# A change to a kernel

A Trainium2 kernel in Tile for eight cores. Each change is traced through the code before it is run; then its result is given, and at the end why.

## The inputs

From the reference program:

~~~python
D_MODEL = 1024
BATCH = 1
SEQ = 128
DEPTH = 1
DEC_BATCH = 1
DEC_SEQ = 512
PAST_LEN = 128
GRID_W = 64
N_HEADS = 6
HEAD_DIM = 64
V_DIM = 2 * HEAD_DIM
ATTN_QK_WIDTH = N_HEADS * 2 * HEAD_DIM
ATTN_V_WIDTH = N_HEADS * V_DIM
N_FOURIER_GROUPS = 4
FOURIER_GROUP_DIM = 64
FOURIER_WIDTH = N_FOURIER_GROUPS * FOURIER_GROUP_DIM
IN_WIDTH = 2 * ATTN_QK_WIDTH + ATTN_V_WIDTH + FOURIER_WIDTH + 2 * D_MODEL
N_EXPERTS = 16
CAPACITY_FACTOR = 2
D_FF = 2816
ROPE_THETA = 10000.0
Q_BLOCK = 128
EPS = 1e-6
SUBLN_EPS = 1e-5
N_MOD = 6
kernel_name = 'hybrid_diffusion_diffattn_fnet_ec'
_drawn_inputs = setup_float32
def setup_float32(seed: int = 0) -> dict:
    key = jax.random.key(0)
    ks = jax.random.split(key, 32)
    f32 = jnp.float32
    nrm = lambda k, shape, s: jax.random.normal(k, shape, f32) * s
    return {
        'x_prompt': nrm(ks[0], (BATCH, SEQ, D_MODEL), 1.0),
        'x_sample': nrm(ks[1], (DEC_BATCH, DEC_SEQ, D_MODEL), 1.0),
        'c': nrm(ks[2], (DEC_BATCH, D_MODEL), 1.0),
        'cache_k': nrm(ks[3], (DEC_BATCH, DEPTH, N_HEADS, PAST_LEN, 2 * HEAD_DIM), 1.0),
        'cache_v': nrm(ks[4], (DEC_BATCH, DEPTH, N_HEADS, PAST_LEN, V_DIM), 1.0),
        'c_ctx': nrm(ks[5], (D_MODEL,), 1.0),
        'w_mod': nrm(ks[6], (DEPTH, D_MODEL, N_MOD * D_MODEL), 0.5 * D_MODEL ** -0.5),
        'b_mod': nrm(ks[7], (DEPTH, N_MOD * D_MODEL), 0.02),
        'g_pre_mix': 1.0 + nrm(ks[8], (DEPTH, D_MODEL), 0.02),
        'g_post_mix': 1.0 + nrm(ks[9], (DEPTH, D_MODEL), 0.02),
        'g_pre_ffn': 1.0 + nrm(ks[10], (DEPTH, D_MODEL), 0.02),
        'g_post_ffn': 1.0 + nrm(ks[11], (DEPTH, D_MODEL), 0.02),
        'w_in': nrm(ks[12], (DEPTH, D_MODEL, IN_WIDTH), D_MODEL ** -0.5),
        'lam_q1': nrm(ks[13], (DEPTH, HEAD_DIM), 0.1),
        'lam_k1': nrm(ks[14], (DEPTH, HEAD_DIM), 0.1),
        'lam_q2': nrm(ks[15], (DEPTH, HEAD_DIM), 0.1),
        'lam_k2': nrm(ks[16], (DEPTH, HEAD_DIM), 0.1),
        'g_subln': 1.0 + nrm(ks[17], (DEPTH, V_DIM), 0.02),
        'w_proj_attn': nrm(ks[18], (DEPTH, ATTN_V_WIDTH, D_MODEL), ATTN_V_WIDTH ** -0.5),
        'w_proj_fourier': nrm(ks[19], (DEPTH, FOURIER_WIDTH, D_MODEL), FOURIER_WIDTH ** -0.5),
        'w_out': nrm(ks[20], (DEPTH, D_MODEL, D_MODEL), D_MODEL ** -0.5),
        'w_router': nrm(ks[21], (DEPTH, D_MODEL, N_EXPERTS), D_MODEL ** -0.5),
        'w_gate': nrm(ks[22], (DEPTH, N_EXPERTS, D_MODEL, D_FF), D_MODEL ** -0.5),
        'w_up': nrm(ks[23], (DEPTH, N_EXPERTS, D_MODEL, D_FF), D_MODEL ** -0.5),
        'w_down': nrm(ks[24], (DEPTH, N_EXPERTS, D_FF, D_MODEL), D_FF ** -0.5),
    }
def setup_float32(seed=0):
    import zlib
    import numpy as np
    out = dict(_drawn_inputs(seed))
    spreads = {}
    factors = {'g_post_ffn': 8.0, 'lam_k1': 2.902, 'lam_k2': 2.874, 'g_subln': 3.295}
    for name, (base, spread) in spreads.items():
        noise = np.random.default_rng([zlib.crc32(name.encode()), seed]).standard_normal(out[name].shape)
        drawn = base * np.exp(spread * noise) if base else spread * noise
        out[name] = __import__('jax').numpy.asarray(drawn.astype(out[name].dtype))
    for name, factor in factors.items():
        out[name] = (out[name] * factor).astype(out[name].dtype)
    return out
def setup_inputs():
    return {k: jnp.asarray(v).astype(jnp.bfloat16) for k, v in setup_float32(0).items()}
~~~

## The kernel

This version passes the check below. Parts that the changes do not touch are left out, as marked.

~~~python
import numpy as np
import concourse.bass as bass
from concourse import mybir
C8 = ("core_a", "core_b", "hbm")
F32 = mybir.dt.float32
BF = mybir.dt.bfloat16
ACT = mybir.ActivationFunctionType
ALU = mybir.AluOpType
AX = mybir.AxisListType
GROUPS = [list(range(8))]
NF = 2816
def input_shard_spec():
    e = (None, C8, None, None)
    return {"w_gate": e, "w_up": e, "w_down": e, "w_mod": (None, None, C8), "b_mod": (None, C8)}
def _tables():
    import ml_dtypes
    bf = ml_dtypes.bfloat16
    p = np.arange(128)
    ident = np.eye(128)
    swap = np.zeros((128, 128))
    for dst in range(128):
        i = dst % 32
        if i < 16:
# ... lines 24 to 36 stand in the diff
    d64 = np.concatenate([np.kron(np.eye(2), np.cos(a64)) * sc, np.kron(np.eye(2), -np.sin(a64)) * sc], 1)
    tt = (4 * np.arange(128)[None, :] + np.arange(4)[:, None]).reshape(-1)
    ang = 2 * np.pi * ((p[:, None] * tt[None, :]) % 512) / 512
    f = np.concatenate([np.cos(ang), np.sin(ang), -np.cos(ang), d64], 1)
# ... lines 41 to 57 stand in the diff
        return T.matmul(out, lhsT, rhs, start=start, stop=stop, skip_group_check=True)
    def hl(hi, lo, src, eng=None):
        S.copy(hi, src)
        V.tensor_tensor(lo, src, hi, ALU.subtract)
    wg, wu, wd = ins["w_gate"], ins["w_up"], ins["w_down"]
    last_w = []
    def wdma(out, in_):
        i = SY.dma_start(out=out, in_=in_)
# ... lines 66 to 69 left out
        last_w.append(i)
        return i
    import contextlib
    st = contextlib.ExitStack()
    with st:
        keep = st.enter_context(tc.sbuf_pool(name="keep", bufs=1))
        psum_st = contextlib.ExitStack()
        psum = psum_st.enter_context(tc.psum_pool(name="psum", bufs=1))
        big = st.enter_context(tc.sbuf_pool(name="big", bufs=1))
        KB = 1024
        class Zone:
            def __init__(self, lo, hi):
                self.pos, self.hi = int((lo - 26) * KB), int((hi - 26) * KB)
            def tile(self, shape, dt, name, bufs=1):
                n = int(np.prod(shape[1:])) * (4 if dt == F32 else 2)
                n = (n + 31) // 32 * 32
                off = self.pos
                self.pos += n * bufs
                assert self.pos <= self.hi, (name, self.pos, self.hi)
                if bufs == 1:
                    return big.tile(shape, dt, name=name, offset=off)
                return lambda i: big.tile(shape, dt, name=f"{name}{i}", offset=off + (i % bufs) * n)
        nbank = [0]
        def bank(name, dt=F32, b=None):
            if b is None:
# ... lines 95 to 101 stand in the diff
        order = []
        for e in range(2):
            for u in range(11):
                order += [(e, 0, u), (e, 1, u)]
            order += [(e, 2, u) for u in range(11)]
        def free_zone(lo, hi):
            a = lo
            while a + 4 <= hi + 1e-6:
                slots.append(int((a - 26) * KB))
                a += 4
        def load(n):
            for _ in range(n):
                i = loaded[0]
                if i >= len(order):
                    return
                e, wch, u = order[i]
                t = big.tile([128, 2048], BF, name=f"w{i}", offset=slots[i] if i < NS else slots[i - NS])
                if wch == 2:
                    v = t[:].rearrange("p (a d) -> p a d", a=2)
                    wdma(v, wd[0, e, u * 256:(u + 1) * 256, :].rearrange("(p a) d -> p a d", a=2))
                else:
                    v = t[:].rearrange("p (k f) -> p k f", k=8)
                    w = wg if wch == 0 else wu
                    wdma(v, w[0, e, :, u * 256:(u + 1) * 256].rearrange("(k p) f -> p k f", p=128))
# ... lines 126 to 137 stand in the diff
        mall = keep.tile([128, 48, 2], F32, name="mall")
        a1x = keep.tile([128, 8, 80], F32, name="a1x")
        a2x = keep.tile([128, 8, 80], F32, name="a2x")
        g2x = keep.tile([128, 8, 80], F32, name="g2x")
        s2x = keep.tile([128, 8, 80], F32, name="s2x")
# ... lines 143 to 152 stand in the diff
        four = Zone(131, 171)
        wpo = Zone(171, 203)
        gpay = mix.tile([128, 8, 2, 80], F32, name="gpay")
# ... lines 156 to 163 stand in the diff
        SY.dma_start(out=vrc[0:8, :], in_=ins["c"][0].rearrange("(k p) -> k p", p=128))
        SY.dma_start(out=vrc[16:22, :], in_=ins["b_mod"][0].rearrange("(k p) -> k p", p=128))
        S.dma_start(out=vrc[8:16, :], in_=ins["c_ctx"].rearrange("(k p) -> k p", p=128))
        wm = xpool.tile([128, 8, 768], BF, name="wm")
        wmsrc = ins["w_mod"][0].rearrange("(k p) f -> p k f", p=128)
        SY.dma_start(out=wm[:, 0:4], in_=wmsrc[:, 0:4])
        S.dma_start(out=wm[:, 4:8], in_=wmsrc[:, 4:8])
        xt = xpool.tile([128, 5, 1024], BF, name="xt")
        xsrc = ins["x_sample"][0].rearrange("(i p) d -> p i d", p=128)
        SY.dma_start(out=xt[:, 0:2], in_=xsrc[:, 0:2])
        SY.dma_start(out=xt[:, 2:4], in_=xsrc[:, 2:4])
        SY.dma_start(out=xt[:, 4], in_=ins["x_prompt"][0])
        G.memset(idb[:], 0.0)
        G.affine_select(idb[:], idb[:], [[-1, 128]], ALU.not_equal, 1.0, base=0, channel_multiplier=1)
# ... lines 178 to 181 left out
        G.dma_start(out=vrow[38:39, :], in_=ins["g_subln"][0:1, :])
# ... lines 183 to 185 left out
        win = hpool.tile([128, 5, 8, 128], BF, name="win")
# ... lines 187 to 209 left out
        mready = V.scalar_tensor_tensor(mloc[:], mloc[:], 0.5, cnd[:, 16:22].unsqueeze(2).broadcast_to([128, 6, 2]), ALU.mult, ALU.add)
        with tc.collective(replica_groups=GROUPS, shared_outs=[mall[:]], sems=1) as cc:
            cc.remote_dma_broadcast_einops(
                mall[:].rearrange("p (r c) s -> p r (c s)", r=8), mloc[:].rearrange("p c s -> p (c s)"), remote_sem=cc.sems[0], repeat="R p f -> S p R f"
            )
            cc.wait_inc(cc.sems[0], 16, acquire=[mall[:]])
# ... lines 216 to 219 left out
        after(win_load(1, 768), mready)
        win_load(2, 1536)
        ck = mix.tile([128, 128], BF, name="ck")
# ... lines 223 to 230 stand in the diff
        vhi = att.tile([128, 6, 128], BF, name="vhi")
        vlo = att.tile([128, 6, 128], BF, name="vlo")
        cb = four.tile([128, 2, 1792], BF, name="cb")
        SY.dma_start(out=cb[:], in_=d_cb[:, :].rearrange("p (a f) -> p a f", a=2))
        lamr = mix.tile([128, 4, 64], BF, name="lamr")
        for j, nm in enumerate(["lam_q1", "lam_k1", "lam_q2", "lam_k2"]):
            G.dma_start(out=lamr[:, j, :], in_=ins[nm][0:1, :].broadcast_to([128, 64]))
        wpa = wpo.tile([128, 6, 1024], BF, name="wpa")
        wpf = wpo.tile([128, 2, 1024], BF, name="wpf")
        wo = wpo.tile([128, 8, 1024], BF, name="wo")
        SY.dma_start(out=wpa[:], in_=ins["w_proj_attn"][0].rearrange("(k p) f -> p k f", p=128))
        SY.dma_start(out=wpf[:], in_=ins["w_proj_fourier"][0].rearrange("(k p) f -> p k f", p=128))
        SY.dma_start(out=wo[:], in_=ins["w_out"][0].rearrange("(k p) f -> p k f", p=128))
        xo = mix.tile([80, 1024], BF, name="xo")
# ... lines 245 to 250 stand in the diff
            return mall[:, 8 * i:8 * i + 8, :]
        def gv(j):
            return vT[:, 8 * j:8 * j + 8]
# ... lines 254 to 256 left out
        for i in range(5):
            pb = bank("pxt", BF, 4 + i % 4)
            for k in range(8):
                T.transpose(pb[:, k * 128:(k + 1) * 128], xt[:, i, k * 128:(k + 1) * 128], idb[:])
            V.tensor_copy(xT[:, :, i * 128:(i + 1) * 128], pb[:].rearrange("p (a b) -> p a b", a=8))
            S.activation(junk[:], xt[:, i], ACT.Square, accum_out=ss[:, i:i + 1])
        pv2 = bank("pv2", BF, 1)
# ... lines 264 to 284 left out
        khi = att.tile([128, 768], BF, name="khi")
# ... lines 286 to 337 left out
        SY.dma_start(out=vhi[:, 0, :], in_=ins["cache_v"][0, 0, bass.ds(head, 1)].rearrange("o t d -> (o t) d"))
# ... lines 339 to 342 left out
        def gate_mm(j, b0, b1, k0, k1):
            gb[j] = b0, b1
            for k in range(k0, k1):
                for hx in (hhi, hlo):
                    f = k == 0 and hx is hhi
                    l = k == 7 and hx is hlo
                    mm(b0, win[:, 3 + j, k], hx[:, k, 0:512], f, l)
                    mm(b1[:, 0:128], win[:, 3 + j, k], hx[:, k, 512:640], f, l)
                    if hx is hhi:
                        mm(b1[:, 128:132], win[:, 3 + j, k], shm[:, k].rearrange("p s h -> p (s h)"), False, k == 7)
        def gate_fin(j):
            ge = gef_
            b0, b1 = gb[j]
            V.reduce_sum(zb[:, 3 + j], b1[:, 128:132].rearrange("p (s h) -> p s h", s=2), axis=AX.X)
            V.tensor_scalar(zb[:, 3 + j], zb[:, 3 + j], 0.5, None, ALU.mult)
            V.tensor_tensor(ge[:, 0:512], b0, rstb[:, 0:512], ALU.mult)
            V.tensor_tensor(ge[:, 512:640], b1[:, 0:128], rstb[:, 512:640], ALU.mult)
            S.activation(gpay[:, :, j, 0:64], ge[:, 0:512].rearrange("p (s t) -> p s t", s=8), ACT.Tanh, scale=0.5, bias=zb[:, 3 + j, 0:1])
            S.activation(gpay[:, :, j, 64:80], ge[:, 512:640].rearrange("p (s t) -> p s t", s=8), ACT.Tanh, scale=0.5, bias=zb[:, 3 + j, 1:2])
        V.reduce_sum(zb[:, 0:3], bsh[:, 0:12].rearrange("p (j s h) -> p j s h", j=3, s=2), axis=AX.X)
        for j, src in enumerate((bq, bk)):
# ... lines 364 to 393 left out
        pfn = att.tile([128, 2, 640], F32, name="p", bufs=2)
        mxf = att.tile([128, 12], F32, name="mx", bufs=5)
        ahf = att.tile([128, 640], BF, name="ah", bufs=2)
        alf = att.tile([128, 640], BF, name="al", bufs=2)
        sqf = att.tile([128, 128], F32, name="sq", bufs=2)
        on = att.tile([128, 5, 128], F32, name="on")
        gate_fin(0)
        psum_st.close()
        att_st = contextlib.ExitStack()
        apsum = att_st.enter_context(tc.psum_pool(name="apsum", bufs=1))
        pts, mxs, sbk, ptb, ahs = {}, {}, {}, {}, {}
        def nkeys(qi):
            return 128 if qi == 4 else 640
        def s_mm(qi):
            qs = slice(qi * 128, qi * 128 + 128)
            sbk[qi] = bs = [apsum.tile([128, 1024], F32, name="bs", tag=f"s{c}") for c in range(2)]
            mxs[qi] = mxf(qi)
            for c in range(2):
                rr = slice(64 * c, 64 * c + 64)
                b, kk = (bs[c][:, 384:512], slice(640, 768)) if qi == 4 else (bs[c][:, 512:1024], slice(128, 640))
                mm(b, qhi[rr, qs], khi[rr, kk], True, False)
                if qi < 4:
                    o = bs[c][:, 384:512]
                    mm(o, qhi[rr, qs], khi[rr, 0:128], True, False)
                    mm(o, qlo[rr, qs], khi[rr, 0:128], False, True)
                mm(b, qlo[rr, qs], khi[rr, kk], False, False)
                mm(b, qhi[rr, qs], klo[rr, kk], False, True)
        def s_max(qi):
            mx, bs, nk = mxs[qi], sbk[qi], nkeys(qi)
# ... lines 423 to 432 stand in the diff
            V.reciprocal(mx[:, 10:12], mx[:, 8:10])
            V.scalar_tensor_tensor(mx[:, 9:10], mx[:, 11:12], lam[:, 2:3], mx[:, 8:9], ALU.mult, ALU.mult)
            V.scalar_tensor_tensor(p[:, 0, 0:nk], p[:, 1, 0:nk], mx[:, 9:10], p[:, 0, 0:nk], ALU.mult, ALU.add)
        def a_tr(qi):
            p, nt = pts[qi], nkeys(qi) // 128
# ... lines 438 to 444 stand in the diff
        def a_lo(qi):
            ah, al = ahs[qi]
            nk = nkeys(qi)
            V.tensor_tensor(al[:, 0:nk], ptb[qi][:, 0:nk], ah[:, 0:nk], ALU.subtract)
        pos = {}
        def a_av(qi):
            ah, al = ahs[qi]
            po = pos[qi] = apsum.tile([128, 512], F32, name="po", tag="po")
            seq = []
            for t in range(nkeys(qi) // 128):
                vt = 5 if qi == 4 else t
                a = slice(t * 128, (t + 1) * 128)
                seq.append((ah[:, a], vhi[:, vt]))
                if vt > 0:
                    seq.append((ah[:, a], vlo[:, vt]))
                seq.append((al[:, a], vhi[:, vt]))
# ... lines 461 to 467 stand in the diff
        def a_fin(qi):
            mx = mxs[qi]
            V.tensor_scalar(on[:, qi], pos[qi][:, 0:128], mx[:, 10:11], mx[:, 1:2], ALU.mult, ALU.mult)
# ... lines 471 to 473 left out
        def dmm(out, terms):
            seq = []
            for idx, toff, r in terms:
                rh = cb[:, 0, 0:1536].rearrange("p (a t) -> p a t", a=3)[:, toff:toff + 2, r * 128:(r + 1) * 128]
                rl = cb[:, 1, 0:1536].rearrange("p (a t) -> p a t", a=3)[:, toff:toff + 2, r * 128:(r + 1) * 128]
                h_, l_ = (vhi[:, 5], vlo[:, 5]) if idx == 5 else (bh[:, idx], bl[:, idx])
# ... lines 480 to 495 left out
        def fft_b(r):
            terms = [[(0, 0, 0)], [(2, 0, 1), (4, 1, 1)], [(1, 0, 2)], [(2, 0, 3), (3, 1, 3)], [(5, 0, 0)]][r]
            o = apsum.tile([128, 512], F32, name="pf", tag="pf")[:, 0:256].rearrange("p (a u) -> p a u", a=2)
# ... lines 499 to 506 left out
            return lambda: V.scalar_tensor_tensor(dstl, o, w, dsth, ALU.mult, ALU.subtract)
        def fft_c(t0, n):
            o = apsum.tile([128, 512], F32, name="pf", tag="pf")[:, 0:n]
            sl = slice(t0, t0 + n)
            seq = []
            for a in range(2):
                cs = slice(1536 + a * 128, 1536 + a * 128 + 128)
                seq += [(cb[:, 0, cs], xh[:, a, sl]), (cb[:, 1, cs], xh[:, a, sl]), (cb[:, 0, cs], xl[:, a, sl])]
            for m, (l, r) in enumerate(seq):
# ... lines 516 to 530 stand in the diff
                f = pieces.pop(0)()
                if f is not None:
                    late.append(f)
        late = []
# ... lines 535 to 573 stand in the diff
            V.scalar_tensor_tensor(pay[:, sl], pt[:, 0:n * 128], gsub[:], fmm[:, sl], ALU.mult, ALU.add)
        for sl, d0, w in ((slice(0, 512), 0, 64), (slice(512, 640), 64, 16)):
# ... lines 576 to 606 stand in the diff
            T.transpose(pxo[:, k * 80:(k + 1) * 80], xo[:, k * 128:(k + 1) * 128], idb[0:80, 0:80])
        V.tensor_copy(xTo[:], pxo[:, 0:640].rearrange("p (k t) -> p k t", k=8))
        tb = keep.tile([128, 8, 2, 3], F32, name="tb")
        V.tensor_tensor(tb[:, :, :, 0], mod(2), gv(1).unsqueeze(2).broadcast_to([128, 8, 2]), ALU.mult)
        V.tensor_tensor(tb[:, :, :, 1], mod(5), gv(3).unsqueeze(2).broadcast_to([128, 8, 2]), ALU.mult)
        V.tensor_scalar(tb[:, :, :, 2], mod(4), 1.0, None, ALU.add)
# ... lines 613 to 632 stand in the diff
                dt_ = hf * 4 + d4
                ds_ = slice(dt_ * 128, dt_ * 128 + 128)
                o = slice(d4 * 80, d4 * 80 + 80)
                for e in range(6):
                    for a in range(2):
                        mm(pa[:, o], wpa[:, e, ds_], orec[:, e, a], e == 0 and a == 0, e == 5 and a == 1)
# ... lines 639 to 782 stand in the diff
        ye = [fp.tile([80, 1024], BF, name=f"ye{e}") for e in range(2)]
        hidf = fp.tile([128, 22, 80], BF, name="hid", bufs=2)
        sgf = fp.tile([128, 480], F32, name="sg", bufs=2)
        groups = [(0, 6), (6, 12), (12, 18), (18, 22)]
        nsg = 0
        for e in range(2):
            hid = hidf(e)
            for j0, j1 in groups:
                n = (j1 - j0) * 80
                bg, bu = bank("bg"), bank("bu")
# ... lines 793 to 824 left out
        with tc.collective(replica_groups=GROUPS, shared_outs=[cr[:]], sems=1) as cc:
            cc.remote_dma_broadcast_einops(cr[:], cp[:].rearrange("p s k t -> p s (k t)"), remote_sem=cc.sems[0], rearrange="R p S f -> S p R f")
            cc.wait_inc(cc.sems[0], 16, acquire=[cr[:]])
        y2 = fp.tile([128, 8, 80], F32, name="y2")
        y2q = fp.tile([128, 8, 80], F32, name="y2q")
        for hf in range(2):
# ... lines 831 to 833 left out
            h4 = slice(hf * 4, hf * 4 + 4)
# ... lines 835 to 846 left out
        for hf in range(2):
            ph = bank("phf")
# ... lines 849 to 852 left out
        with tc.collective(replica_groups=GROUPS, shared_outs=[fin[:]], sems=1) as cc:
            cc.remote_dma_broadcast_einops(fin[:], fr[:], remote_sem=cc.sems[0], repeat="R p f -> S p R f")
            cc.wait_inc(cc.sems[0], 16, acquire=[fin[:]])
        SY.dma_start(out=outs[1][0].rearrange("(r p) d -> p r d", r=8), in_=fin[0:64])
        S.dma_start(out=outs[0][0].rearrange("(r p) d -> p r d", r=8), in_=fin[64:80])
~~~

## The check

Each version is built for the chip and then run in the instruction-level simulator with its race detector on. The run must end, and the outputs must be finite and agree with the reference within bounds. A version can fail by a data race, a semaphore race, a deadlock, NaN or inf, wrong values, a read of memory that it has not written, or a refusal by the build. The simulator fills memory that was never written with NaN and refuses most reads of bytes that still belong to an earlier tile. Tile gives a tile its slot at its first write; tiles of one tag take their slots in the order in which the code first writes them, while other ready work may be reordered; a deadlock over slots is found when the kernel is built.

## Change 1, to the kernel above

~~~diff
--- before.py
+++ after.py
@@ -24,13 +24,11 @@
             swap[dst + 16, dst] = -1.0
         else:
             swap[dst - 16, dst] = 1.0
-    i2 = np.zeros((128, 64))
-    i2[p, p % 64] = 1.0
     fr = 10000.0 ** (-(p % 16) / 16.0)
     isrow = (p % 64) < 32
     t = np.arange(512)
     ar = fr[:, None] * np.where(isrow[:, None], (t // 64)[None, :], (t % 64)[None, :])
-    consta = np.concatenate([ident, swap, i2, np.cos(ar), np.sin(ar)], 1).astype(np.float32)
+    consta = np.concatenate([swap, np.cos(ar), np.sin(ar)], 1).astype(np.float32)
     q = np.arange(64)
     a64 = 2 * np.pi * ((q[:, None] * q[None, :]) % 64) / 64
     sc = 1.0 / np.sqrt(512 * 64)
@@ -41,17 +39,23 @@
     fh = f.astype(np.float32).astype(bf)
     fl = (f - fh.astype(np.float64)).astype(bf)
     constb = np.concatenate([fh, fl], 1)
+    rr = p // 16
+    wl = rr[None, :] > rr[:, None]
+    wm_ = p[None, :] >= p[:, None]
+    wn = rr[None, :] >= rr[:, None]
+    win = (np.concatenate([wl, wl, wl, wm_, wn, wn, wn], 1) * 1e-37).astype(bf)
     msk = np.zeros((8, 128, 2), np.float32)
     msk[:6, :, 0] = 1.0
     msk[6:, :, 1] = 1.0
-    return consta, constb, msk
+    return consta, constb, msk, win
 def kernel(tc, ins, outs):
     nc = tc.nc
     V, S, G, T, SY = nc.vector, nc.scalar, nc.gpsimd, nc.tensor, nc.sync
-    consta, constb, msk = _tables()
+    consta, constb, msk, winc = _tables()
     d_ca = nc.inline_tensor(consta, name="consta")
     d_cb = nc.inline_tensor(constb, name="constb")
     d_msk = nc.inline_tensor(msk, name="mskt")
+    d_win = nc.inline_tensor(winc, name="winc")
     pid = SY.partition_id()
     head = pid % 6
     def mm(out, lhsT, rhs, start, stop):
@@ -95,7 +99,7 @@
                 b = nbank[0] % 8
                 nbank[0] += 1
             return psum.tile([128, 512 if dt == F32 else 1024], dt, name=name, tag=f"ps{b}")
-        NS = 39
+        NS = 38
         slots = []
         loaded = [0]
         units = {}
@@ -126,12 +130,10 @@
                 units[e, wch, u] = v
                 loaded[0] += 1
         ident = keep.tile([128, 128], F32, name="identf")
-        i2 = keep.tile([128, 64], F32, name="i2")
         idb = keep.tile([128, 128], BF, name="idb")
         ones = keep.tile([128, 128], F32, name="ones")
-        bd = keep.tile([128, 128], F32, name="bd")
-        win_t = keep.tile([128, 960], BF, name="wint")
-        winp = keep.tile([128, 128], BF, name="winp")
+        wint = keep.tile([128, 896], BF, name="wint")
+        dum = keep.tile([128, 1], F32, name="dum")
         iota = keep.tile([128, 64], F32, name="iota")
         msks = keep.tile([128, 2], F32, name="msks")
         vT = keep.tile([128, 64], F32, name="vT")
@@ -143,10 +145,9 @@
         xTo = keep.tile([128, 8, 80], F32, name="xTo")
         epsb = keep.tile([128, 1], F32, name="epsb")
         wr = keep.tile([128, 8, 16], BF, name="wr")
-        wrf = keep.tile([128, 8, 16], F32, name="wrf")
         lam = keep.tile([128, 4], F32, name="lam")
         nhalf = keep.tile([128, 5], F32, name="nhalf")
-        mix = Zone(26, 49)
+        mix = Zone(26, 44.375)
         hpool = Zone(49, 89)
         xpool = Zone(99, 131)
         att = Zone(99, 131)
@@ -156,8 +157,9 @@
         grec = mix.tile([128, 8, 2, 80], F32, name="grec")
         opay = mix.tile([128, 8, 2, 80], BF, name="opay")
         orec = mix.tile([128, 8, 2, 80], BF, name="orec")
-        kvp = mix.tile([128, 2, 128], BF, name="kvp")
-        kvr = mix.tile([128, 8, 2, 128], BF, name="kvr")
+        kvz = Zone(44.375, 49)
+        kvp = kvz.tile([128, 2, 128], BF, name="kvp")
+        kvr = kvz.tile([128, 8, 2, 128], BF, name="kvr")
         man_st = contextlib.ExitStack()
         man_st.enter_context(tc.manual_schedule(engines={mybir.EngineType.PE, mybir.EngineType.DVE, mybir.EngineType.Activation, mybir.EngineType.SP}))
         vrc = keep.tile([22, 128], BF, name="vrc")
@@ -223,8 +225,8 @@
         SY.dma_start(out=ck[:], in_=ins["cache_k"][0, 0, bass.ds(head, 1)].rearrange("o t d -> (o t) d"))
         ca = four.tile([128, consta.shape[1]], F32, name="ca")
         SY.dma_start(out=ca[:], in_=d_ca[:, :])
-        swap = ca[:, 128:256]
-        rCf, rSf = ca[:, 320:832], ca[:, 832:1344]
+        swap = ca[:, 0:128]
+        rCf, rSf = ca[:, 128:640], ca[:, 640:1152]
         win_load(3, 2560)
         win_load(4, 3584)
         SY.dma_start(out=msks[:], in_=d_msk[bass.ds(pid, 1)].rearrange("o p t -> (o p) t"))
@@ -245,6 +247,7 @@
         SY.dma_start(out=xo[0:64], in_=ins["x_sample"][0, bass.ds(pid * 64, 64)])
         SY.dma_start(out=xo[64:80], in_=ins["x_prompt"][0, bass.ds(pid * 16, 16)])
         SY.dma_start(out=wr[:], in_=ins["w_router"][0].rearrange("(k p) e -> p k e", p=128))
+        SY.dma_start(out=wint[:], in_=d_win[:, :])
         free_zone(89, 99)
         load(2)
         def mod(i):
@@ -423,10 +426,12 @@
             for c in range(2):
                 V.reduce_max(mx[:, c:c + 1], bs[c][:, 384:384 + nk], axis=AX.X)
                 V.tensor_scalar(mx[:, 4 + c:5 + c], mx[:, c:c + 1], -0.125, None, ALU.mult)
-        def s_exp(qi):
+        def s_exp(qi, c):
             mx, bs, nk = mxs[qi], sbk[qi], nkeys(qi)
-            p = pts[qi] = pfn(qi)
-            for c in range(2):
+            if c == 0:
+                pts[qi] = pfn(pos_[qi])
+            p = pts[qi]
+            if True:
                 S.activation(p[:, c, 0:nk], bs[c][:, 384:384 + nk], ACT.Exp, scale=0.125, bias=mx[:, 4 + c:5 + c], accum_out=mx[:, 8 + c:9 + c])
         def s_mix(qi):
             mx, p, nk = mxs[qi], pts[qi], nkeys(qi)
@@ -438,7 +443,7 @@
             pt = ptb[qi] = apsum.tile([128, 1024], F32, name="pt", tag="pt")
             for t in range(nt):
                 T.transpose(pt[:, t * 128:(t + 1) * 128], p[:, 0, t * 128:(t + 1) * 128], ident[:])
-            ahs[qi] = ahf(qi), alf(qi)
+            ahs[qi] = ahf(pos_[qi]), alf(pos_[qi])
         def a_hi(qi):
             nk = nkeys(qi)
             S.copy(ahs[qi][0][:, 0:nk], ptb[qi][:, 0:nk])
@@ -461,7 +466,7 @@
             for n, (l, r) in enumerate(seq):
                 mm(po[:, 0:128], l, r, n == 0, n == len(seq) - 1)
             mx = mxs[qi]
-            sq = sqf(qi)
+            sq = sqf(pos_[qi])
             S.activation(sq[:], po[:, 0:128], ACT.Square, scale=mx[:, 10:11], accum_out=mx[:, 0:1])
             G.tensor_scalar(mx[:, 1:2], mx[:, 0:1], 1.0 / 128, 1e-5, ALU.mult, ALU.add)
             G.tensor_tensor(mx[:, 1:2], mx[:, 1:2], nhalf[:, 0:1], ALU.pow)
@@ -516,15 +521,14 @@
                 mm(o, l, r, m == 0, m == 5)
             S.activation(fmm[:, sl], o, ACT.Copy, scale=msks[:, 1:2])
         fft_a()
+        seq_ = [0, 4, 1, 2, 3]
+        pos_ = {q: n for n, q in enumerate(seq_)}
         s_mm(0)
         s_max(0)
-        s_exp(0)
-        gt = apsum.tile([128, 1024], F32, name="gt", tag="pt")
-        gate_mm(1, gt[:, 0:512], gt[:, 512:1024], 0, 5)
-        s_mm(1)
-        gate_mm(1, gt[:, 0:512], gt[:, 512:1024], 5, 8)
+        s_exp(0, 0)
+        s_exp(0, 1)
+        s_mm(4)
         s_mix(0)
-        gate_fin(1)
         pieces = [lambda r=r: fft_b(r) for r in range(5)] + [lambda a=a: fft_c(*a) for a in ((0, 256), (256, 256), (512, 128))]
         def piece():
             if pieces:
@@ -535,39 +539,43 @@
         def flush():
             while late:
                 late.pop(0)()
-        for i in range(5):
-            if i < 4:
-                s_max(i + 1)
-                s_exp(i + 1)
+        for n, i in enumerate(seq_):
+            nx = seq_[n + 1] if n < 4 else None
+            if nx is not None:
+                s_max(nx)
+                s_exp(nx, 0)
             flush()
             a_tr(i)
-            if 0 < i < 4:
+            a_hi(i)
+            if nx is not None:
+                s_exp(nx, 1)
+            a_lo(i)
+            if n < 4:
                 piece()
-            if i < 3:
-                s_mm(i + 2)
-            a_hi(i)
-            a_lo(i)
-            if i > 0:
-                a_fin(i - 1)
+            if n < 3:
+                s_mm(seq_[n + 2])
+            if n == 4:
+                gate_mm(1, gt[:, 0:512], gt[:, 512:1024], 3, 5)
+            a_av(i)
+            if n > 0:
+                a_fin(seq_[n - 1])
             flush()
-            if i < 4:
-                s_mix(i + 1)
-            a_av(i)
-            piece()
+            if nx is not None:
+                s_mix(nx)
+            if n < 4:
+                piece()
+            if n == 3:
+                gt = apsum.tile([128, 1024], F32, name="gt", tag="s0")
+                gate_mm(1, gt[:, 0:512], gt[:, 512:1024], 0, 3)
+        gate_mm(1, gt[:, 0:512], gt[:, 512:1024], 5, 8)
         flush()
-        a_fin(4)
-        att_st.close()
-        psum = st.enter_context(tc.psum_pool(name="psum2", bufs=1))
-        pk = bank("pk", BF, 1)
-        T.transpose(pk[:, 0:128], khi[:, 640:768], idb[:])
-        S.copy(kvp[:, 0], pk[:, 0:128])
-        G.tensor_copy(kvp[:, 1], vhi[:, 5])
+        a_fin(seq_[4])
         free_zone(49, 89)
         gsub = keep.tile([128, 1], F32, name="gsub")
         V.tensor_scalar(gsub[:], vT[:, 38:39], 1.0 - (0.8 - 0.6 * float(np.exp(0.0))), msks[:, 0:1], ALU.mult, ALU.mult)
         pay = four.tile([128, 640], F32, name="pay")
         for i0, n in ((0, 4), (4, 1)):
-            pt = bank("pot", F32, 6 + i0 // 4)
+            pt = apsum.tile([128, 1024], F32, name="pot", tag="pt") if n == 4 else apsum.tile([128, 512], F32, name="pot", tag="pf")
             for i in range(n):
                 T.transpose(pt[:, i * 128:(i + 1) * 128], on[:, i0 + i], ident[:])
             sl = slice(i0 * 128, (i0 + n) * 128)
@@ -576,31 +584,25 @@
             hi = opay[:, :, 0, d0:d0 + w]
             lo = opay[:, :, 1, d0:d0 + w]
             hl(hi, lo, pay[:, sl].rearrange("p (s t) -> p s t", s=8))
-        with tc.collective(replica_groups=GROUPS, shared_outs=[grec[:], orec[:], kvr[:]], sems=3) as cc:
+        gate_fin(1)
+        S.activation(dum[:], ones[:, 0:1], ACT.Sqrt)
+        att_st.close()
+        psum = st.enter_context(tc.psum_pool(name="psum2", bufs=1))
+        pk = psum.tile([128, 1024], BF, name="pk", tag="ps1")
+        T.transpose(pk[:, 0:128], khi[:, 640:768], idb[:])
+        S.copy(kvp[:, 0], pk[:, 0:128])
+        G.tensor_copy(kvp[:, 1], vhi[:, 5])
+        with tc.collective(replica_groups=GROUPS, shared_outs=[grec[:], orec[:]], sems=2) as cc:
             cc.remote_dma_broadcast_einops(
                 grec[:].rearrange("p s a t -> p s (a t)"), gpay[:].rearrange("p s a t -> p s (a t)"), remote_sem=cc.sems[0], rearrange="R p S f -> S p R f"
             )
             cc.wait_inc(cc.sems[0], 16, acquire=[grec[:]])
             cc.remote_dma_broadcast_einops(
-                kvr[:].rearrange("p s a t -> p s (a t)"), kvp[:].rearrange("p a t -> p (a t)"), remote_sem=cc.sems[1], repeat="R p f -> S p R f"
+                orec[:].rearrange("p s a t -> p s (a t)"), opay[:].rearrange("p s a t -> p s (a t)"), remote_sem=cc.sems[1], rearrange="R p S f -> S p R f"
             )
-            cc.wait_inc(cc.sems[1], 16, acquire=[kvr[:]])
-            cc.remote_dma_broadcast_einops(
-                orec[:].rearrange("p s a t -> p s (a t)"), opay[:].rearrange("p s a t -> p s (a t)"), remote_sem=cc.sems[2], rearrange="R p S f -> S p R f"
-            )
-            cc.wait_inc(cc.sems[2], 16, acquire=[orec[:]])
-        G.memset(bd[:], 0.0)
-        G.memset(bd[0:64, 0:64], 1.0)
-        G.memset(bd[64:128, 64:128], 1.0)
+            cc.wait_inc(cc.sems[1], 16, acquire=[orec[:]])
         G.memset(epsb[:], 1e-6)
-        G.memset(win_t[:], 1e-37)
-        for hh in range(2):
-            G.affine_select(win_t[64 * hh:64 * hh + 64, :], win_t[64 * hh:64 * hh + 64, :], [[1, 960]], ALU.is_ge, 0.0, base=-448, channel_multiplier=-1)
-        G.memset(winp[:], 1e-37)
-        G.affine_select(winp[:], winp[:], [[1, 128]], ALU.is_ge, 0.0, base=0, channel_multiplier=-1)
         G.iota(iota[:], [[1, 64]], base=0, channel_multiplier=0, allow_small_or_imprecise_dtypes=True)
-        G.tensor_copy(wrf[:], wr[:])
-        G.tensor_copy(i2[:], ca[:, 256:320])
         man_st.close()
         pxo = bank("pxo", BF)
         for k in range(8):
@@ -613,20 +615,17 @@
         V.tensor_tensor(tb[:, :, :, 2], tb[:, :, :, 2], gv(2).unsqueeze(2).broadcast_to([128, 8, 2]), ALU.mult)
         for s, sl in ((0, slice(0, 64)), (1, slice(64, 80))):
             w = sl.stop - sl.start
-            for dst, src in ((a1x, tb[:, :, s, 0]), (a2x, tb[:, :, s, 1]), (g2x, tb[:, :, s, 2]), (s2x, mod(3)[:, :, s])):
+            for dst, src in ((a1x, tb[:, :, s, 0]), (g2x, tb[:, :, s, 2]), (s2x, mod(3)[:, :, s]), (a2x, tb[:, :, s, 1])):
                 G.tensor_copy(dst[:, :, sl], src.unsqueeze(2).broadcast_to([128, 8, w]))
-        for h in range(6):
-            SY.dma_start(out=outs[2][0, 0, h], in_=kvr[:, h, 0])
-            SY.dma_start(out=outs[3][0, 0, h], in_=kvr[:, h, 1])
         free_zone(131, 171)
         free_zone(115, 131)
         load(24)
         tok = Zone(99, 115)
         tok2 = Zone(171, 204)
         mgh = tok.tile([128, 8, 80], BF, name="mgh")
-        taf = tok.tile([128, 4, 80], F32, name="ta", bufs=1)
-        tff = tok.tile([128, 4, 80], F32, name="tf", bufs=1)
         mgl = tok.tile([128, 8, 80], BF, name="mgl")
+        ta = tok.tile([128, 4, 80], F32, name="ta")
+        tf = tok.tile([128, 4, 80], F32, name="tf")
         for hf in range(2):
             pa, pf = bank("pa"), bank("pfb")
             for d4 in range(4):
@@ -639,144 +638,137 @@
                 for e in range(2):
                     for a in range(2):
                         mm(pf[:, o], wpf[:, e, ds_], orec[:, 6 + e, a], e == 0 and a == 0, e == 1 and a == 1)
-            ta, tf = taf, tff
             h4 = slice(hf * 4, hf * 4 + 4)
             V.scalar_tensor_tensor(ta[:], grec[:, h4, 0], 1.0, pa[:, 0:320].rearrange("p (k t) -> p k t", k=4), ALU.add, ALU.mult)
             V.scalar_tensor_tensor(tf[:], grec[:, h4, 1], 1.0, pf[:, 0:320].rearrange("p (k t) -> p k t", k=4), ALU.add, ALU.mult)
             V.tensor_tensor(ta[:], ta[:], tf[:], ALU.add)
             S.activation(mgh[:, h4], ta[:], ACT.Copy, scale=0.5)
             V.scalar_tensor_tensor(mgl[:, h4], ta[:], 0.5, mgh[:, h4], ALU.mult, ALU.subtract)
-        yT = tok.tile([128, 8, 80], F32, name="yT")
+        ya = tok.tile([128, 8, 80], F32, name="ya")
         ysq = tok.tile([128, 8, 80], F32, name="ysq")
-        for hf in range(2):
-            py = bank("py")
-            for e4 in range(4):
-                es = slice((hf * 4 + e4) * 128, (hf * 4 + e4 + 1) * 128)
-                o = slice(e4 * 80, e4 * 80 + 80)
-                for k in range(8):
-                    mm(py[:, o], wo[:, k, es], mgh[:, k], k == 0, False)
-                    mm(py[:, o], wo[:, k, es], mgl[:, k], False, k == 7)
-            h4 = slice(hf * 4, hf * 4 + 4)
-            v = py[:, 0:320].rearrange("p (k t) -> p k t", k=4)
-            S.activation(ysq[:, h4], v, ACT.Square)
-            V.tensor_copy(yT[:, h4], v)
-        def norm_rstd(sqt, name):
+        pys = [bank("py"), bank("py")]
+        for k in range(8):
+            for e in range(8):
+                o = pys[e // 4][:, (e % 4) * 80:(e % 4) * 80 + 80]
+                mm(o, wo[:, k, e * 128:(e + 1) * 128], mgh[:, k], k == 0 and e % 4 == 0, False)
+                mm(o, wo[:, k, e * 128:(e + 1) * 128], mgl[:, k], False, k == 7)
+        def tt2(out, in0, in1, op):
+            V.tensor_tensor(out[:, 0:5], in0[:, 0:5], in1[:, 0:5], op)
+            G.tensor_tensor(out[:, 5:8], in0[:, 5:8], in1[:, 5:8], op)
+        def norm_rstd(name):
             b = bank("pn")
             for k in range(8):
-                mm(b[:, 0:80], ones[:], sqt[:, k], k == 0, k == 7)
+                mm(b[:, 0:80], ones[:], ysq[:, k], k == 0, k == 7)
             r = tok.tile([128, 80], F32, name=name)
             S.activation(r[:], b[:, 0:80], ACT.Sqrt, scale=1.0 / 1024, bias=epsb[:])
             V.reciprocal(r[:], r[:])
             return r[:].unsqueeze(1).broadcast_to([128, 8, 80])
+        for hf in range(2):
+            h4 = slice(hf * 4, hf * 4 + 4)
+            v = pys[hf][:, 0:320].rearrange("p (k t) -> p k t", k=4)
+            S.activation(ysq[:, h4], v, ACT.Square)
+            V.tensor_tensor(ya[:, h4], v, a1x[:, h4], ALU.mult)
+        r1 = norm_rstd("r1")
         x1 = keep.tile([128, 8, 80], F32, name="x1")
-        r1 = norm_rstd(ysq, "r1")
-        V.tensor_tensor(yT[:], yT[:], r1, ALU.mult)
-        V.tensor_tensor(yT[:], yT[:], a1x[:], ALU.mult)
-        V.tensor_tensor(x1[:], xTo[:], yT[:], ALU.add)
-        S.activation(ysq[:], x1[:], ACT.Square)
-        r2 = norm_rstd(ysq, "r2")
-        h2 = tok.tile([128, 8, 80], F32, name="h2")
-        V.tensor_tensor(h2[:], x1[:], r2, ALU.mult)
-        V.tensor_tensor(h2[:], h2[:], g2x[:], ALU.mult)
-        V.tensor_tensor(h2[:], h2[:], s2x[:], ALU.add)
-        free_zone(26, 46)
-        load(5)
-        h2d = tok2.tile([128, 8, 128], F32, name="h2d")
-        G.tensor_copy(h2d[:, :, 0:64], h2[:, :, 0:64])
-        G.tensor_copy(h2d[:, :, 64:128], h2[:, :, 0:64])
+        tt2(ya, ya, r1, ALU.mult)
+        tt2(x1, xTo, ya, ALU.add)
+        S.activation(ysq[:, 0:5], x1[:, 0:5], ACT.Square)
+        S.activation(ysq[:, 5:8], x1[:, 5:8], ACT.Square)
+        tt2(ya, x1, g2x, ALU.mult)
+        r2 = norm_rstd("r2")
+        S.activation(dum[:], epsb[:], ACT.Exp)
+        h2b = tok.tile([128, 8, 80], BF, name="h2b")
+        h2l = tok.tile([128, 8, 80], BF, name="h2l")
+        tt2(ya, ya, r2, ALU.mult)
+        tt2(ya, ya, s2x, ALU.add)
+        for ks in (slice(0, 5), slice(5, 8)):
+            S.copy(h2b[:, ks], ya[:, ks])
+        tt2(h2l, ya, h2b, ALU.subtract)
+        free_zone(26, 44.375)
+        load(4)
+        h2r = tok2.tile([80, 1024], BF, name="h2r")
+        ph = bank("ph", BF)
+        for k in range(8):
+            T.transpose(ph[0:80, k * 128:(k + 1) * 128], h2b[:, k], idb[:])
         pl = bank("pl")
-        for k in range(8):
-            mm(pl[:, 0:16], h2d[:, k], wrf[:, k], k == 0, k == 7)
-        pl2 = bank("pl2")
-        for k in range(8):
-            mm(pl2[0:16, 0:16], h2[:, k, 64:80], wrf[:, k], k == 0, k == 7)
-        apay = keep.tile([128, 8], F32, name="apay")
-        appay = keep.tile([16, 8, 2], F32, name="appay")
-        for src, np_ in ((pl, 128), (pl2, 16)):
-            sm = keep.tile([128, 2], F32, name=f"sm{np_}")
-            ex = keep.tile([128, 16], F32, name=f"ex{np_}")
-            V.reduce_max(sm[0:np_, 0:1], src[0:np_, 0:16], axis=AX.X, negate=True)
-            S.activation(ex[0:np_], src[0:np_, 0:16], ACT.Exp, bias=sm[0:np_, 0:1], accum_out=sm[0:np_, 1:2])
-            V.reciprocal(sm[0:np_, 1:2], sm[0:np_, 1:2])
-            if np_ == 128:
-                ev = ex[:].rearrange("p (s e) -> p s e", e=2)
-                V.tensor_scalar(apay[0:64], ev[0:64, :, 0], sm[0:64, 1:2], None, ALU.mult)
-                V.tensor_scalar(apay[64:128], ev[64:128, :, 1], sm[64:128, 1:2], None, ALU.mult)
-            else:
-                V.tensor_scalar(appay[:].rearrange("p s e -> p (s e)"), ex[0:16], sm[0:16, 1:2], None, ALU.mult)
-        h2r = tok2.tile([80, 1024], BF, name="h2r")
-        for hf in range(2):
-            ph = bank("ph")
-            for k4 in range(4):
-                T.transpose(ph[0:80, k4 * 128:(k4 + 1) * 128], h2[:, hf * 4 + k4], ident[:])
-            S.copy(h2r[:, hf * 512:(hf + 1) * 512], ph[0:80, :])
-        a1 = keep.tile([128, 8], F32, name="a1")
-        apr = keep.tile([128, 2], F32, name="apr")
-        h2s = tok2.tile([64, 8, 1024], BF, name="h2s")
-        h2p = tok2.tile([128, 1024], BF, name="h2p")
-        with tc.collective(replica_groups=GROUPS, shared_outs=[a1[:], apr[:], h2s[:], h2p[:]], sems=4) as cc:
-            cc.remote_dma_broadcast_einops(a1[:].unsqueeze(2), apay[:].unsqueeze(2), remote_sem=cc.sems[0], rearrange="R p S f -> S p R f")
+        for a, hx in enumerate((h2b, h2l)):
+            for k in range(8):
+                mm(pl[0:80, 0:16], hx[:, k], wr[:, k], a == 0 and k == 0, a == 1 and k == 7)
+        sm = keep.tile([80, 2], F32, name="sm")
+        ex = keep.tile([80, 16], F32, name="ex")
+        apay = keep.tile([80, 16], F32, name="apay")
+        V.reduce_max(sm[:, 0:1], pl[0:80, 0:16], axis=AX.X, negate=True)
+        S.activation(ex[:], pl[0:80, 0:16], ACT.Exp, bias=sm[:, 0:1], accum_out=sm[:, 1:2])
+        V.reciprocal(sm[:, 1:2], sm[:, 1:2])
+        V.tensor_scalar(apay[:], ex[:], sm[:, 1:2], None, ALU.mult)
+        S.copy(h2r[:, 0:512], ph[0:80, 0:512])
+        V.tensor_copy(h2r[:, 512:1024], ph[0:80, 512:1024])
+        S.activation(dum[:], epsb[:], ACT.Silu)
+        a1 = keep.tile([128, 5, 2], F32, name="a1")
+        h2g = tok2.tile([128, 5, 1024], BF, name="h2g")
+        with tc.collective(replica_groups=GROUPS, shared_outs=[a1[:], h2g[:], kvr[:]], sems=3) as cc:
+            cc.remote_dma_broadcast_einops(
+                a1[:], apay[:].rearrange("p (s e) -> p s e", e=2), remote_sem=cc.sems[0], rearrange="R (g p) S e -> S (R p) g e", sizes={"p": 16}
+            )
             cc.wait_inc(cc.sems[0], 16, acquire=[a1[:]])
-            cc.remote_dma_broadcast_einops(apr[:], appay[:], remote_sem=cc.sems[1], rearrange="R p S e -> S (R p) e")
-            cc.wait_inc(cc.sems[1], 16, acquire=[apr[:]])
-            cc.remote_dma_broadcast_einops(h2s[:], h2r[0:64, :], remote_sem=cc.sems[2], repeat="R p f -> S p R f")
-            cc.wait_inc(cc.sems[2], 16, acquire=[h2s[:]])
-            cc.remote_dma_broadcast_einops(h2p[:], h2r[64:80, :], remote_sem=cc.sems[3], repeat="R p f -> S (R p) f")
-            cc.wait_inc(cc.sems[3], 16, acquire=[h2p[:]])
+            cc.remote_dma_broadcast_einops(h2g[:], h2r[:], remote_sem=cc.sems[1], repeat="R (g p) f -> S (R p) g f", sizes={"p": 16})
+            cc.wait_inc(cc.sems[1], 16, acquire=[h2g[:]])
+            cc.remote_dma_broadcast_einops(
+                kvr[:].rearrange("p s a t -> p s (a t)"), kvp[:].rearrange("p a t -> p (a t)"), remote_sem=cc.sems[2], repeat="R p f -> S p R f"
+            )
+            cc.wait_inc(cc.sems[2], 16, acquire=[kvr[:]])
         xe = keep.tile([128, 8, 2, 80], BF, name="xe")
         pg = [keep.tile([80, 8, 80], BF, name=f"pg{e}") for e in range(2)]
-        rd = tok.tile([128, 8, 64], F32, name="rd")
-        V.tensor_tensor(rd[:], i2[:].unsqueeze(1).broadcast_to([128, 8, 64]), a1[:].unsqueeze(2).broadcast_to([128, 8, 64]), ALU.mult)
-        prow = bank("prow")
-        mm(prow[:], bd[:], rd[:].rearrange("p a b -> p (a b)"), True, True)
-        rank = keep.tile([128, 8], F32, name="rank")
+        rank = keep.tile([128, 5, 2], F32, name="rank")
         jk = tok2.tile([128, 512], BF, name="jk")
-        for r in range(8):
-            V.scalar_tensor_tensor(jk[:], prow[:], a1[:, r:r + 1], win_t[:, 448 - 64 * r:960 - 64 * r], ALU.subtract, ALU.is_ge, accum_out=rank[:, r:r + 1])
-        rdp = tok2.tile([128, 2, 128], F32, name="rdp")
-        V.tensor_tensor(rdp[:], ident[:].unsqueeze(1).broadcast_to([128, 2, 128]), apr[:].unsqueeze(2).broadcast_to([128, 2, 128]), ALU.mult)
-        prp = bank("prp")
-        mm(prp[:, 0:256], ones[:], rdp[:].rearrange("p a b -> p (a b)"), True, True)
-        rankp = keep.tile([128, 2], F32, name="rankp")
+        rd = tok2.tile([128, 2, 5, 128], F32, name="rd")
+        prows = []
         for e in range(2):
-            V.scalar_tensor_tensor(jk[:, 0:128], prp[:, e * 128:(e + 1) * 128], apr[:, e:e + 1], winp[:], ALU.subtract, ALU.is_ge, accum_out=rankp[:, e:e + 1])
-        oh = tok2.tile([64, 8, 2, 64], BF, name="oh")
+            idv = ident[:].unsqueeze(1).broadcast_to([128, 5, 128])
+            V.tensor_tensor(rd[:, e], idv, a1[:, :, e].unsqueeze(2).broadcast_to([128, 5, 128]), ALU.mult)
+            pr = bank("prow"), bank("prp")
+            mm(pr[0][:], ones[:], rd[:, e, 0:4].rearrange("p a b -> p (a b)"), True, True)
+            mm(pr[1][:, 0:128], ones[:], rd[:, e, 4], True, True)
+            prows.append(pr)
+        oh = tok2.tile([128, 4, 2, 64], BF, name="oh")
         ohp = tok2.tile([128, 2, 16], BF, name="ohp")
         for e in range(2):
-            ps = slice(64 * e, 64 * e + 64)
-            V.tensor_tensor(oh[:, :, e], iota[ps].unsqueeze(1).broadcast_to([64, 8, 64]), rank[ps].unsqueeze(2).broadcast_to([64, 8, 64]), ALU.is_equal)
-        V.tensor_tensor(ohp[:], iota[:, 0:16].unsqueeze(1).broadcast_to([128, 2, 16]), rankp[:].unsqueeze(2).broadcast_to([128, 2, 16]), ALU.is_equal)
+            for g in range(4):
+                V.scalar_tensor_tensor(jk[:], prows[e][0][:], a1[:, g, e:e + 1], wint[:, (3 - g) * 128:(3 - g) * 128 + 512], ALU.subtract, ALU.is_ge, accum_out=rank[:, g, e:e + 1])
+            V.scalar_tensor_tensor(jk[:, 0:128], prows[e][1][:, 0:128], a1[:, 4, e:e + 1], wint[:, 384:512], ALU.subtract, ALU.is_ge, accum_out=rank[:, 4, e:e + 1])
+            V.tensor_tensor(oh[:, :, e], iota[:].unsqueeze(1).broadcast_to([128, 4, 64]), rank[:, 0:4, e].unsqueeze(2).broadcast_to([128, 4, 64]), ALU.is_equal)
+        V.tensor_tensor(ohp[:], iota[:, 0:16].unsqueeze(1).broadcast_to([128, 2, 16]), rank[:, 4].unsqueeze(2).broadcast_to([128, 2, 16]), ALU.is_equal)
         for hf in range(2):
             pxe = bank("pxe")
             for k4 in range(4):
                 ks = slice((hf * 4 + k4) * 128, (hf * 4 + k4 + 1) * 128)
-                for r in range(8):
-                    mm(pxe[:, k4 * 128:(k4 + 1) * 128], h2s[:, r, ks], oh[:, r].rearrange("p e s -> p (e s)"), r == 0, r == 7)
+                for g in range(4):
+                    mm(pxe[:, k4 * 128:(k4 + 1) * 128], h2g[:, g, ks], oh[:, g].rearrange("p e s -> p (e s)"), g == 0, g == 3)
             pv4 = pxe[:].rearrange("p (k e s) -> p k e s", k=4, e=2)
             for e in range(2):
                 (S.copy if e else V.tensor_copy)(xe[:, hf * 4:hf * 4 + 4, e, 0:64], pv4[:, :, e])
         pxp = bank("pxp")
         for k in range(8):
-            mm(pxp[:, k * 32:k * 32 + 32], h2p[:, k * 128:(k + 1) * 128], ohp[:].rearrange("p e s -> p (e s)"), True, True)
+            mm(pxp[:, k * 32:k * 32 + 32], h2g[:, 4, k * 128:(k + 1) * 128], ohp[:].rearrange("p e s -> p (e s)"), True, True)
         for e in range(2):
-            V.tensor_copy(xe[:, :, e, 64:80], pxp[:, 0:256].rearrange("p (k e s) -> p k e s", k=8, e=2)[:, :, e])
-        a1b = tok2.tile([64, 2, 8], F32, name="a1b")
-        V.tensor_copy(a1b[:, 0], a1[0:64])
-        V.tensor_copy(a1b[:, 1], a1[64:128])
-        ohg = tok2.tile([64, 8, 2, 64], BF, name="ohg")
+            (S.copy if e else V.tensor_copy)(xe[:, :, e, 64:80], pxp[:, 0:256].rearrange("p (k e s) -> p k e s", k=8, e=2)[:, :, e])
+        ohg = tok2.tile([128, 4, 2, 64], BF, name="ohg")
         for e in range(2):
-            G.tensor_tensor(ohg[:, :, e], oh[:, :, e], a1b[:, e].unsqueeze(2).broadcast_to([64, 8, 64]), ALU.mult)
+            G.tensor_tensor(ohg[:, :, e], oh[:, :, e], a1[:, 0:4, e].unsqueeze(2).broadcast_to([128, 4, 64]), ALU.mult)
         ohgp = tok2.tile([128, 2, 16], BF, name="ohgp")
-        G.tensor_tensor(ohgp[:], ohp[:], apr[:].unsqueeze(2).broadcast_to([128, 2, 16]), ALU.mult)
+        G.tensor_tensor(ohgp[:], ohp[:], a1[:, 4].unsqueeze(2).broadcast_to([128, 2, 16]), ALU.mult)
         for e in range(2):
             G.memset(pg[e][:], 0.0)
             pt = bank("ptg", BF)
-            for r in range(8):
-                T.transpose(pt[0:64, r * 64:(r + 1) * 64], ohg[:, r, e], idb[0:64, 0:64])
-            V.tensor_copy(pg[e][0:64, :, 0:64], pt[0:64, 0:512].rearrange("p (r t) -> p r t", r=8))
+            for g in range(4):
+                T.transpose(pt[0:64, g * 128:(g + 1) * 128], ohg[:, g, e], idb[:])
+            V.tensor_copy(pg[e][0:64, :, 0:64].rearrange("s r (g p) -> s g r p", g=4), pt[0:64, 0:512].rearrange("s (g r p) -> s g r p", g=4, r=8))
             pt2 = bank("ptg2", BF)
             T.transpose(pt2[64:80, 0:128], ohgp[:, e], idb[:])
             V.tensor_copy(pg[e][64:80, :, 64:80], pt2[64:80, 0:128].rearrange("p (r t) -> p r t", r=8))
+        for h in range(6):
+            SY.dma_start(out=outs[2][0, 0, h], in_=kvr[:, h, 0])
+            SY.dma_start(out=outs[3][0, 0, h], in_=kvr[:, h, 1])
         free_zone(171, 203)
         load(8)
         fp = Zone(99, 115)
~~~

### Trace

1. The hunks, in order.
 - `_tables`: `consta` becomes swap, cos, sin; a new bf16 `win` table is returned and inlined as `winc`.
 - `NS` 39 to 38.
 - keep tiles: `i2`, `bd`, `win_t`, `winp`, `wrf` go; `wint` [128,896] and `dum` come.
 - `mix` is cut to 26–44.375; `kvp`/`kvr` move to `kvz` 44.375–49.
 - `ca` columns are renumbered; `wint` is loaded by SP.
 - `s_exp` is split by c; p, ah, al and sq are indexed by `pos_`.
 - The attention loop runs 0,4,1,2,3; `a_av(i)` now precedes `a_fin(seq_[n - 1])`; gate 1 moves to tag s0 and is cut into three parts.
 - `pot` moves to apsum; `gate_fin(1)` and `pk` move; the kv broadcast moves to the later collective.
 - The output projection is k-outer; norms are split between DVE and Pool; the router uses hi/lo bf16; gather layout becomes [128,5,...].

2. Table columns. `swap` 0:128, cos 128:640, sin 640:1152; the width is 128+512+512 = 1152. `i2`'s reader is deleted. What fills `identf` stands in left-out lines, so nothing printed shows it reading `ca`.

3. Zones. The printed mix tiles are gpay 5120, grec 5120, opay 2560, orec 2560, ck 256, lamr 512, xo 2048: 18176 bytes. The new limit is 18.375*1024 = 18816, leaving 640 for unseen tiles. The old layout had 23552-18176-4608 = 768. The left-out lines decide that 128-byte difference. `kvz` needs 512+4096 = 4608 of 4736.

4. Weight slots. 89–99 gives 2, 49–89 gives 10, 131–171 gives 10, 115–131 gives 4, 26–44.375 gives 4 (26, 30, 34, 38; 42+4 is too far), 171–203 gives 8: 38 = `NS`. Loads 2+24 = 26 against 26 slots, +4 = 30, +8 = 38. The last mix slot ends at 42, below `kvr`, so a late kv broadcast is not overwritten.

5. Does the new order of `a_av` and `a_fin` block tag `po`? With one buffer, the first matmul of `a_av(4)` needs the slot of `pos[0]`, whose last reader `a_fin(0)` is traced later. PE waits for DVE. In trips 0 and 1 DVE holds, before `a_fin(0)`, `s_max(4)`, `a_lo(0)`, `s_mix(4)`, `s_max(1)`, `a_lo(4)` and the flushes. `a_lo(4)` needs `a_tr(4)` and `a_hi(4)`, both ahead of `a_av(4)` on their queues. `a_fin(0)` itself reads `mx[:, 1:2]` from Pool, which follows the Square of the previous trip. Nothing there waits for `a_av(4)`. The same holds at n=2, 3 and 4; the last `a_fin(3)` has no successor in `po`. There is no cycle, only a stall.

6. Tags s0 and s1. `s_exp(0,0)`, `s_exp(0,1)` precede `s_mm(4)`. Trip 0: both exps of 4, then `s_mm(1)`. Trip 2: both exps of 2, then `s_mm(3)`. Trip 3: both exps of 3, then `gt` takes s0. Banks: s0 2, s1 2, pt 2, po 1, pf 1 = 8.

7. Gate 1 runs k 0–3, 3–5, 5–8 in the same two banks. `f` is true at k=0 only, once per bank; the 128:132 matmul with start False follows and finds clear bits. For groups that share a bank the Trainium skill's PSUM page gives, as one way, clearing only with the first matmul issued there; a single clear is what occurs. The matmuls of `a_av` between them use another bank. `gate_fin(1)` reads before `att_st.close()`. Where `gef_` and `rstb` live is left out.

8. Rotating SBUF buffers. `pos_` is 0→0, 4→1, 1→2, 2→3, 3→4, so neighbours alternate. `pfn(2)` for query 1 overwrites the p of query 0 after `a_tr(0)` is traced. With plain qi, 0 and 4 would share; `pos_` avoids it. `mxf(qi)` has five buffers.

9. Pieces. Two per trip for n=0..3 make eight. Each late closure is flushed before the next piece: after `a_fin`, then at the top of the next trip. `fft_b(4)` is piece one of trip 2, flushed before `fft_c(0,256)`.

10. The projection. `pys` has start only at k=0, e%4==0. For e=1 the bits were cleared by e=0 and its columns are overwritten, then accumulated. Can the scheduler, no longer manual, put e=1 ahead of e=0? Both read `mgh[:, 0]` and resident `wo`, become ready together and lie in one bank, so code order stands between them.

11. Norm algebra. `ya = v*a1x*r1`, `x1 = xTo+ya`, then `x1*g2x*r2+s2x`: the earlier product in another order. Pool's share 5:8 reads only SBUF tiles (`r1` is an SBUF tile), which matters because Pool cannot touch PSUM. tok totals 13440 bytes of 16384; tok2 about 20.6 KB of 33.

12. Router and layout. `h2b + h2l` against bf16 `wr` gives logits [80,16] in one group. Core R row g*16+p lands at partition 16R+p, block g, so g=0..3 is token 64R+16g+p and g=4 prompt token 16R+p. `h2g` uses the same map.

13. Ties. Slice (3-g)*128 aligns block 3-g+g' with column block g'. For g'<g it is `wl`: 1e-37 only for R'>R, so the same core's earlier blocks count ties. For g'=g it is `wm_`, P'>=P. For g'>g it is `wn`, R'>=R. g=0 reads 384:896, g=3 0:512, the prompt 384:512. Self gives 0 >= 1e-37, false. 1e-37 is a normal bf16 value. The order matches token order.

14. Are the new one-hots used consistently? `pxe` sums four K=128 matmuls over g. Transposed `ohg` gives columns (g r p), copied to `pg` viewed "s g r p" from t=(g p): partition plus three dims. Prompt `pt2` at 64:80 keeps (r t).

15. Can the einops form split source partitions as `(g p)`? The Trainium skill's DMA page warns that an SBUF-side pattern stepping whole partitions in a later dim mis-addresses. How the helper cuts the transfer into DMAs is not printed, nor how a `wait_inc` of 16 counts them. No printed line shows a single such pattern being issued, so this stays open as builder behaviour.

16. Producers. `wint` is written by SP before its only reads. `epsb` is set by Pool before `dum`'s later activations and the Sqrt bias. `kvr` is acquired before the output DMAs, now traced after that collective. `dum` is never read.

17. Weighing. The riskiest new order, `a_av` before `a_fin` on one `po` buffer, closes because DVE reaches `a_fin` with nothing after `a_av` in its way. The riskiest new data path is the `(g p)` broadcast, whose index map agrees with `wint`, `pxe` and `pg`. No fault follows from printed lines; the forecast is a pass, with the unprinted helper and 128 bytes of mix as residual doubt.

Verdict before the run: it passes the check (chance of passing: 76 in 100).

### Result

The version passed the check.

## Why change 1 passed

A near version deadlocked:

~~~text
concourse.bass_interp.DeadlockException: Deadlock detected!
Tile w29_1414 (needed by I-1415, InstDMACopy from kernel.py::69) is waiting for a slot of tag 'offset=12288 bytes=4096 bufs=1 align_bytes=32' of pool 'big' (bufs=1); live tiles on the bytes of that tag's free slots: kvp_127.
If tiles on the same bytes must be live at the same time, give one of them other bytes, for example with offset= or a larger ring window.
Core 0, ins I-1457, InstRemoteDMABroadcastHostgenTriggerAnt from kernel.py::708 deadlocked waiting for instruction I-1415, InstDMACopy from kernel.py::69 to start in instruction I-1457
[cut]
~~~

From that version to this one:

~~~diff
--- before.py
+++ after.py
@@ -100,5 +100,5 @@
                 nbank[0] += 1
             return psum.tile([128, 512 if dt == F32 else 1024], dt, name=name, tag=f"ps{b}")
-        NS = 39
+        NS = 38
         slots = []
         loaded = [0]
@@ -148,5 +148,5 @@
         lam = keep.tile([128, 4], F32, name="lam")
         nhalf = keep.tile([128, 5], F32, name="nhalf")
-        mix = Zone(26, 49)
+        mix = Zone(26, 44.375)
         hpool = Zone(49, 89)
         xpool = Zone(99, 131)
@@ -158,6 +158,7 @@
         opay = mix.tile([128, 8, 2, 80], BF, name="opay")
         orec = mix.tile([128, 8, 2, 80], BF, name="orec")
-        kvp = mix.tile([128, 2, 128], BF, name="kvp")
-        kvr = mix.tile([128, 8, 2, 128], BF, name="kvr")
+        kvz = Zone(44.375, 49)
+        kvp = kvz.tile([128, 2, 128], BF, name="kvp")
+        kvr = kvz.tile([128, 8, 2, 128], BF, name="kvr")
         man_st = contextlib.ExitStack()
         man_st.enter_context(tc.manual_schedule(engines={mybir.EngineType.PE, mybir.EngineType.DVE, mybir.EngineType.Activation, mybir.EngineType.SP}))
@@ -684,6 +685,6 @@
             S.copy(h2b[:, ks], ya[:, ks])
         tt2(h2l, ya, h2b, ALU.subtract)
-        free_zone(26, 46)
-        load(5)
+        free_zone(26, 44.375)
+        load(4)
         h2r = tok2.tile([80, 1024], BF, name="h2r")
         ph = bank("ph", BF)
~~~

The place most easily broken is the SBUF bytes shared by late weight slots and `kvp`/`kvr`. The change moves the kv broadcast into the later collective, behind the weight load that follows `h2l`.

In the near version `kvp` followed `orec` in `mix`: 5120+5120+2560+2560 = 15360, so `kvp` held bytes 15360–15872 and `kvr` 15872–19968. `free_zone(26, 46)` gave offsets 0, 4096, 8192, 12288 and 16384, and `load(5)` issued w26 to w30. w29 needed 12288–16384, which contains `kvp`. The message names exactly that offset and `kvp_127`. By Tile's slot rule, printed in the message, w29 must wait until `kvp` is free, so until the broadcast has read it. The message also says that a broadcast trigger, I-1457, waits for I-1415 to start; its line 708 is, counted from the hunk headers, the `with tc.collective` that holds the kv broadcast, and this closes the cycle. What makes the trigger wait is not printed. Slot 16384 and the last 512 bytes of slot 12288 also lay on `kvr`, a second overlap (not run alone).

Here `kvz = Zone(44.375, 49)` puts `kvp` at 18816–19328 and `kvr` at 19328–23424. `free_zone(26, 44.375)` stops after the slot at 38, because 42+4 exceeds 44.375, so the slots end at 16384. `load(4)` and `NS = 38` match. The kernel before the change kept the old layout safely because its kv broadcast was traced ahead of those loads.

The trace in hindsight. Step 4 decided it: slots 26, 30, 34 and 38, total 38, ending below `kvr` (and below `kvp`, the tile in the message, which it does not name). Its words "so a late kv broadcast is not overwritten" name the wrong hazard: Tile holds the load back, and the near run deadlocked with `kvp` live on w29's bytes. Step 17 ranks `po` and the `(g p)` broadcast as riskiest and leaves this overlap out. The recounted totals in steps 3, 4, 11 and 13 hold, except that step 11's "about 20.6 KB of 33" mixes units: the printed tok2 tiles take 20608 bytes, which is about 20.1 KB where `KB = 1024`, and they still fit.

The pass settles step 3's doubt (the unseen `mix` tiles fit in 640 bytes), and in the simulator step 15's on the `(g p)` split. It does not settle step 15 for a chip. Steps 2, 3, 7 and 15 rested partly on left-out lines or an unprinted helper; step 10's scheduler order was inferred.

To carry over. When a broadcast is moved behind weight loads that reuse an offset-addressed zone, list the byte range of its source and destination against each slot loaded before it. Tile waits for a live tile on those bytes, and the wait can close a cycle.
